# A change to a kernel

A Trainium2 kernel in raw Bass. Each change is traced through the code before it is run; then its result is given, and at the end why.

## The inputs

From the reference program:

~~~python
D_MODEL = 2048
BATCH = 1
SEQ = 256
DEPTH = 1
HEAD_DIM = 128
N_MLSTM_HEADS = D_MODEL // 2 // HEAD_DIM
N_RET_HEADS = D_MODEL // 2 // HEAD_DIM
D_MLSTM = N_MLSTM_HEADS * HEAD_DIM
D_RET = N_RET_HEADS * HEAD_DIM
D_MIX = D_MLSTM + D_RET
D_PROJ = 4 * D_MLSTM + 2 * N_MLSTM_HEADS + 4 * D_RET
CHUNK = 128
CONV_WIDTH = 4
ROPE_BASE = 10000.0
D_FF = -(-(8 * D_MODEL) // (3 * 256)) * 256
NORM_EPS = 1e-6
kernel_name = "hybrid_mlstm_retention_sandwich_block"
SPLITS = list(np.cumsum([D_MLSTM, D_MLSTM, D_MLSTM, D_MLSTM, N_MLSTM_HEADS, N_MLSTM_HEADS, D_RET, D_RET, D_RET]))
_drawn_inputs = setup_inputs
def setup_inputs(seed: int = 0) -> dict:
    key = jax.random.key(seed)
    ks = jax.random.split(key, 20)
    f32 = jnp.float32
    def nrm(k, shape, scale):
        return jax.random.normal(k, shape, f32) * scale
    def gain(k, shape):
        return 1.0 + 0.02 * jax.random.normal(k, shape, f32)
    x = jax.random.normal(ks[0], (BATCH, SEQ, D_MODEL), f32)
    start = jax.random.randint(ks[1], (BATCH, 1), 0, 1024, dtype=jnp.int32)
    positions = (start + jnp.arange(SEQ, dtype=jnp.int32)[None, :]).astype(jnp.int32)
    b_fgate = jnp.linspace(3.0, 6.0, N_MLSTM_HEADS, dtype=f32)[None, :] + nrm(ks[7], (DEPTH, N_MLSTM_HEADS), 0.01)
    return {
        "x": x,
        "positions": positions,
        "g_mix_pre": gain(ks[2], (DEPTH, D_MODEL)),
        "w_in": nrm(ks[3], (DEPTH, D_MODEL, D_PROJ), D_MODEL ** -0.5),
        "conv_w": nrm(ks[4], (DEPTH, CONV_WIDTH, 2 * D_MLSTM), CONV_WIDTH ** -0.5),
        "conv_b": nrm(ks[5], (DEPTH, 2 * D_MLSTM), 0.02),
        "b_igate": nrm(ks[6], (DEPTH, N_MLSTM_HEADS), 0.1),
        "b_fgate": b_fgate,
        "g_mlstm_head": gain(ks[8], (DEPTH, D_MLSTM)),
        "g_ret_head": gain(ks[9], (DEPTH, D_RET)),
        "w_out": nrm(ks[10], (DEPTH, D_MIX, D_MODEL), D_MIX ** -0.5),
        "g_mix_post": gain(ks[11], (DEPTH, D_MODEL)),
        "g_ffn_pre": gain(ks[12], (DEPTH, D_MODEL)),
        "w_gate": nrm(ks[13], (DEPTH, D_MODEL, D_FF), D_MODEL ** -0.5),
        "w_up": nrm(ks[14], (DEPTH, D_MODEL, D_FF), D_MODEL ** -0.5),
        "w_down": nrm(ks[15], (DEPTH, D_FF, D_MODEL), D_FF ** -0.5),
        "g_ffn_post": gain(ks[16], (DEPTH, D_MODEL)),
    }
def setup_inputs(seed=0):
    import zlib
    import numpy as np
    out = dict(_drawn_inputs(seed))
    spreads = {}
    factors = {'conv_b': 2.695,
     'b_igate': 148.377,
     'g_mlstm_head': 57.431,
     'g_ret_head': 48.551,
     'g_mix_post': 3.541,
     'g_ffn_pre': 3.496,
     'g_ffn_post': 53.543}
    for name, (base, spread) in spreads.items():
        noise = np.random.default_rng([zlib.crc32(name.encode()), seed]).standard_normal(out[name].shape)
        drawn = base * np.exp(spread * noise) if base else spread * noise
        out[name] = __import__('jax').numpy.asarray(drawn.astype(out[name].dtype))
    for name, factor in factors.items():
        out[name] = (out[name] * factor).astype(out[name].dtype)
    return out
~~~

## The kernel

This version passes the check below. Parts that the changes do not touch are left out, as marked.

~~~python
import math
from contextlib import ExitStack
import numpy as np
import concourse.bass as bass
from concourse import mybir
ALU = mybir.AluOpType
ACT = mybir.ActivationFunctionType
F32 = mybir.dt.float32
F32R = mybir.dt.float32r
I32 = mybir.dt.int32
P = 128
SEQ = 256
D = 2048
HD = 128
HEADS = 8
DH = HEADS * HD
D_FF = 5632
KT = D // P
KF = D_FF // P
TT = SEQ // P
CONV = 4
EPS = 1e-6
SCALE = HD ** -0.5
COL_RET = 4 * DH + 2 * HEADS
SUB = 1024
RAW_CHUNKS = 4
AHEAD = 4
R_V = 0
R_IN = R_V + 4
R_OUT = R_IN + 12
R_FF = R_OUT + 4
FF_GROUPS = D_FF // 512
FF_FIRST = 8 * (R_FF + 2)
SEVEN = (2, 4, 6)
class Plan:
    def __init__(self, units):
        self.units = units
        self.size = [4 if kind == "S" else 2 for kind in units]
        self.base = [sum(self.size[:n]) for n in range(len(units) + 1)]
        self.subs = self.base[-1]
        self.after_seven = self.base[units.rindex("S") + 1]
# ... lines 42 to 51 stand in the diff
E_OUT = E_IN + 24
E_FF = E_OUT + 4
E_DOWN = E_FF
# ... lines 55 to 59 left out
LOG_GAMMA = [math.log(1.0 - 2.0 ** (-5.0 - h)) for h in range(HEADS)]
S_SQ, S_VAR, S_SD, S_RSTD = 0, 2, 4, 6
S_PSQ, S_PSUM, S_PBIAS, S_PSD, S_PRSTD = 8, 16, 18, 20, 22
# ... lines 63 to 76 stand in the diff
    return R_IN + 3 * group + 2
X_PIECES = (slice(0, 1024), slice(1024, 2048))
SPLIT_TILES = 4
# ... lines 80 to 83 left out
def head_at(rnd, s, first):
    for group in range(4):
        n, odd = divmod(8 * (rnd - gate_round(group)) + s - first, 2)
# ... lines 87 to 92 left out
FREE = (2, 4, 6, 8)
# ... lines 94 to 98 left out
    rnd, s = rnd - (lag > s), (s - lag) % 8
    if R_IN <= rnd < R_OUT:
        order = wide_order(rnd)
        ends = [order.index((u, 3)) for u in range(2)] if order else (3, 7)
# ... lines 103 to 105 left out
def hybrid_layer(nc, x, positions, g_mix_pre, w_in, conv_w, conv_b, b_igate, b_fgate, g_mlstm_head,
                 g_ret_head, w_out, g_mix_post, g_ffn_pre, w_gate, w_up, w_down, g_ffn_post,
                 inv_freq, out):
    with ExitStack() as ctx:
        def sb(name, shape, dt=F32, stack=ctx):
            return stack.enter_context(nc.sbuf_tensor(name, shape, dt))
        def sem(name):
            return ctx.enter_context(nc.semaphore(name))
        raw = sb("raw", [P, RAW_CHUNKS, 2 * SUB])
        w_hi = sb("w_hi", [P, AHEAD, SUB], F32R)
        w_lo = sb("w_lo", [P, AHEAD, SUB], F32R)
        resid = sb("resid", [P, TT, D])
        columns = sb("columns", [P, 2, P])
        ident, coef = columns[:, 0, :], columns[:, 1, :]
        stat = sb("stat", [P, S_HEAD + 2 * S_HEAD_COLS])
# ... lines 121 to 166 left out
        sb("two_tiles", [P, 2, 2 * SEQ], stack=spare)
        part = sb("part", [P, 4, 512], stack=spare)
        spare.close()
# ... lines 170 to 183 stand in the diff
            if j == 2:
                return s_third[:, 1, 0:2, :], s_third[:, 1, 2:4, :]
            return s_lo12(j), s_lo34[:, j]
        def seven_blocks(piece, q):
            blocks = raw[:, q, :].rearrange("p (a c) -> p a c", c=512)
            return (blocks[:, 1:3, :], blocks[:, 3:4, :], blocks[:, 0::2, :], blocks[:, 1::2, :])[piece]
        def slot_blocks(w, slot, piece):
            return w[:, slot, :].rearrange("p (a c) -> p a c", c=512)[:, 0:1 if piece == 1 else 2, :]
# ... lines 192 to 199 left out
        bank = ctx.enter_context(nc.psum_tensor("bank", [P, 8, 512], F32))
        B_S, B_PV, B_T = 4, 5, 7
# ... lines 202 to 204 left out
        def raw_sub(rnd, s):
            order = wide_order(rnd)
            if order:
                u, q = order[s]
                return q, raw[:, q, :].rearrange("p (k c) -> p k c", c=512)[:, :, 256 * u:256 * u + 256]
            return s // 2, raw[:, s // 2, (s % 2) * SUB:(s % 2 + 1) * SUB]
        def part_of(w, rnd, s):
            part = w[:, s % AHEAD, :]
# ... lines 213 to 216 left out
            return bank[:, 4 + h // 2, (h % 2) * SEQ:(h % 2 + 1) * SEQ]
        def pv_out(a):
# ... lines 219 to 224 stand in the diff
        t2_ready = sem("t2_ready")
        t14_ready = sem("t14_ready")
        p1_out = sem("p1_out")
        part_step = sem("part_step")
        part_done = sem("part_done")
        up_sum = sem("up_sum")
        gate_sum = sem("gate_sum")
        raw_full = [sem(f"raw_full{n}") for n in range(RAW_CHUNKS)]
        hi_done = sem("hi_done")
        lo_done = sem("lo_done")
        sub_done = sem("sub_done")
        acc_free = sem("acc_free")
# ... lines 237 to 246 left out
        sq_done = sem("sq_done")
        var_ready = sem("var_ready")
        bias_ready = sem("bias_ready")
        sd_ready = sem("sd_ready")
        resid_ready = sem("resid_ready")
# ... lines 252 to 286 left out
        tile_full = sem("tile_full")
# ... lines 288 to 296 left out
        ff_lo = sem("ff_lo")
# ... lines 298 to 303 left out
        V_POST2 = V_NORM2 + 1
# ... lines 305 to 308 left out
        Q_POST2 = Q_NORM2 + TT
        CHUNKS = 4
        OUT_PARTS = 4
        def pair_of(group, part, u):
            return 4 * group + 2 * part + u
        block = ctx.enter_context(nc.Block())
        @block.sync
        def _(sp):
            def load(rnd, q, src, wait=True, free=FREE, counted=None):
                if wait:
                    sp.wait_ge(lo_done, (8 * rnd if counted is None else counted) - 8 + free[q])
                k = src.shape[1]
                sp.dma_start(raw[:, q, :].rearrange("p (k c) -> p k c", k=k), src)\
                  .then_inc(raw_full[q], 16)
            def rows(w, k0, n, col, width):
                return w[k0 * P:(k0 + n) * P, bass.ds(col, width)].rearrange("(k p) c -> p k c", p=P)
# ... lines 325 to 354 left out
            with sp.Fori(0, 2) as kind:
                with sp.Fori(0, 2) as half:
                    for n, part in enumerate((0, 1, 3)):
                        for q in range(4):
                            col = COL_RET * kind + 512 * half + part * DH
# ... lines 360 to 367 left out
            with sp.Fori(1, 4) as g:
                for q in range(4):
                    load(g + R_OUT, q, rows(w_out, 4 * q, 4, 512 * g, 512))
# ... lines 371 to 381 stand in the diff
            for n in range(4):
                unit_rows(1, n, FF_FIRST - 8 + FREE[n])
            with sp.Fori(1, FF_GROUPS - 1) as i:
                second_half(i)
# ... lines 386 to 395 stand in the diff
                    cols = slice(c * D // OUT_PARTS, (c + 1) * D // OUT_PARTS)
                    sp.dma_start(out[0, t * P:(t + 1) * P, cols], resid[:, t, cols]).then_inc(stored, 16)
            sp.wait_ge(stored, 16 * TT * OUT_PARTS)
        @block.gpsimd
        def _(pool):
# ... lines 401 to 419 left out
            for h in range(HEADS):
                pool.wait_ge(decay_ready, HEADS + h + 1)
                for c in (0, 2):
                    block_ = decay[:, h, c * P:(c + 1) * P]
                    ins = pool.affine_select(block_, block_, [[1, P]], ALU.is_ge, 0.0, base=0,
                                             channel_multiplier=-1)
# ... lines 426 to 447 stand in the diff
                act.activation(stat[:, S_SPARE + 1:S_SPARE + 2], stat[:, S_SPARE:S_SPARE + 1], ACT.Sqrt)
            def hi(rnd, s, first=False):
                if first:
# ... lines 451 to 453 left out
                if not first:
                    act.wait_ge(raw_full[chunk], 16 * (rnd + 1))
# ... lines 456 to 460 left out
            def ahead(rnd, s):
                act.wait_ge(sub_done, 8 * rnd + s + 1)
                hi(rnd, s + AHEAD)
# ... lines 464 to 620 left out
            def squares(pair, g, t, count, dump=B_S):
                act.wait_ge(sq_done, count + TT * g + t)
                act.activation(bank[:, dump, :], acc(pair)[:, t, :], ACT.Square,
                               accum_out=stat[:, S_PSQ + 4 * t + g:S_PSQ + 4 * t + g + 1])\
                   .then_inc(sq_done, 1)
            def post_root(t, count, norm):
                last_root(stat[:, S_PSD + t:S_PSD + t + 1], t, 3, count + TT * 3 + t + 1, TT + norm)
            def last_squares(t, subs, results, count, dump, pair):
                if t == 0:
                    act.wait_ge(tile_full, results)
                else:
                    act.wait_ge(sub_done, subs)
                squares(pair, 3, t, count, dump)
                post_root(t, count, results)
# ... lines 635 to 678 left out
            def gate_silu(i):
                for t in range(TT):
                    act.wait_ge(gate_sum, 2 * i + (t - 1))
                    act.activation(part[:, 2 * t, :], part[:, 2 * t, :], ACT.Silu,
                                   scale=stat[:, S_RSTD + t:S_RSTD + t + 1]).then_inc(silu_done, 1)
            def turned_hi(i, b0):
                act.wait_ge(ffT_full, i + 1)
                for b in range(2):
                    act.activation(ffT[:, bass.ds(4 * i + 2 * b, 2), 0:SEQ],
                                   bank[:, b0 + b, :].rearrange("p (k c) -> p k c", c=SEQ),
                                   ACT.Copy).then_inc(ff_hi, 1)
            for s in range(AHEAD, 8):
                ahead(R_FF, s)
                if s in (4, 5):
                    act.wait_ge(resid_ready, TT * CHUNKS)
                    act.activation(mixed[:, s - 4, :], resid[:, s - 4, :], ACT.Square,
                                   accum_out=stat[:, S_SQ + s - 4:S_SQ + s - 3]).then_inc(sq_done, 1)
                if s == 6:
                    root(stat[:, S_SD:S_SD + 2], stat[:, S_VAR:S_VAR + 2], 2 * HEADS + 1)
            for s in range(AHEAD):
                ahead(R_FF + 1, s)
                if s == 0:
# ... lines 701 to 730 stand in the diff
                    if m == 1 and not first:
                        first_product(i - 1, FULL, c0)
                    unit_hi(i, odd, plan, m)
                    if m == 0 and first:
                        act.wait_ge(s_summed, 3)
                        for j in range(3):
                            act.activation(s_upper(j), s_sum[:, j], ACT.Copy).then_inc(s_rounded, 1)
# ... lines 738 to 741 left out
            ff_group(1, True, first=True)
            with act.Fori(1, FF_GROUPS // 2) as j:
# ... lines 744 to 775 stand in the diff
            def link(ins):
                steps[0] += 1
                ins.then_inc(dve_step, 1)
                dve.wait_ge(dve_step, steps[0])
            def lo(rnd, s):
                rnd, s = rnd + s // 8, s % 8
                dve.wait_ge(hi_done, 8 * rnd + s + 1)
# ... lines 783 to 1044 left out
            def emptied(pair, dst, gain, g, squares0):
                for t in range(TT):
                    dve.wait_ge(sq_done, squares0 + TT * g + t + 1)
                    ins = dve.tensor_tensor(dst[:, t, 512 * g:512 * (g + 1)], acc(pair)[:, t, :],
# ... lines 1049 to 1056 left out
            def last_columns(dst, gain, squares0, t, sd_count, pair):
                dve.wait_ge(sq_done, squares0 + TT * 3 + t + 1)
                link(dve.tensor_tensor(dst[:, t, 3 * 512:D], acc(pair)[:, t, :], gain[:, 3 * 512:D],
                                       ALU.mult))
                dve.wait_ge(sd_ready, sd_count + t)
                link(dve.reciprocal(stat[:, S_PRSTD + t:S_PRSTD + t + 1],
                                    stat[:, S_PSD + t:S_PSD + t + 1]))
            def add_result(src, t, c0, c1):
                dve.scalar_tensor_tensor(resid[:, t, c0:c1], src[:, t, c0:c1],
                                         stat[:, S_PRSTD + t:S_PRSTD + t + 1], resid[:, t, c0:c1],
                                         ALU.mult, ALU.add).then_inc(resid_ready, 1)
# ... lines 1068 to 1113 left out
            def token_norms():
                dve.wait_ge(sq_done, Q_NORM2 + TT)
                dve.tensor_scalar(stat[:, S_VAR:S_VAR + 2], stat[:, S_SQ:S_SQ + 2], 1.0 / D, EPS,
                                  ALU.mult, ALU.add).then_inc(var_ready, 1)
                dve.wait_ge(sd_ready, V_NORM2)
                dve.reciprocal(stat[:, S_RSTD:S_RSTD + 2], stat[:, S_SD:S_SD + 2]).then_inc(norm2_ready, 1)
            def first_gated():
                dve.wait_ge(sub_done, FF_FIRST)
                for t in range(TT):
                    dve.wait_ge(silu_done, t + 1)
# ... lines 1124 to 1139 stand in the diff
                    dve.wait_ge(silu_done, 2 * i + (t + 1))
                    dve.scalar_tensor_tensor(ff(t), ff(t), stat[:, S_RSTD + t:S_RSTD + t + 1],
                                             part[:, 2 * t, :], ALU.mult, ALU.mult).then_inc(ff_ready, 1)
            def turned_lo(i, b0):
                for b in range(2):
                    dve.wait_ge(ff_hi, 2 * i + (b + 1))
                    two_tiles = ffT[:, bass.ds(4 * i + 2 * b, 2), :]
                    dve.tensor_tensor(two_tiles[:, :, SEQ:2 * SEQ],
                                      bank[:, b0 + b, :].rearrange("p (k c) -> p k c", c=SEQ),
                                      two_tiles[:, :, 0:SEQ].bitcast(F32), ALU.subtract).then_inc(ff_lo, 1)
            def seven_sums(j):
# ... lines 1151 to 1159 left out
                dve.tensor_tensor(s_sum[:, j, 3], a12, s_sum[:, j, 1], ALU.subtract).then_inc(s_summed, 1)
            def seven_lo(j):
                dve.wait_ge(s_rounded, j + 1)
                dve.wait_ge(sub_done, FF_FIRST - 8 + SEVEN[j] + 1)
                for dst, n in zip(s_lower(j), (0, 2)):
                    dve.tensor_tensor(dst, s_sum[:, j, n:n + 2], s_upper(j)[:, n:n + 2].bitcast(F32),
# ... lines 1166 to 1188 stand in the diff
                dve.tensor_tensor(u4, p1, p6, ALU.add).then_inc(part_step, 1)
                dve.wait_ge(part_step, 2 * i - 1)
                dve.tensor_tensor(u3, u4, p7, ALU.add).then_inc(part_step, 1)
                dve.wait_ge(part_step, 2 * i)
                dve.tensor_tensor(u4, u4, p5, ALU.add).then_inc(part_done, 1)
                dve.tensor_tensor(x, u3, p5, ALU.add).then_inc(part_done, 1)
            def ff_group(i, odd, plan=FULL, first=False):
                c0, s0 = sum_banks(odd)
# ... lines 1197 to 1222 left out
            ff_group(1, True, first=True)
            with dve.Fori(1, FF_GROUPS // 2) as j:
# ... lines 1225 to 1263 stand in the diff
                return pe.matmul(out_, lhsT, rhs, start=start, stop=stop, skip_group_check=True)
            def transposed(src, t, b, bank_of):
# ... lines 1266 to 1271 left out
            def sub_columns(rnd, s, act_T, pair, quarter):
                pe.wait_ge(lo_done, 8 * rnd + s + 1)
                slot = s % AHEAD
# ... lines 1275 to 1300 left out
            def sub_tokens(count, slot, act_T, pair, k0, last, tiles=range(TT), w_hi=w_hi, w_lo=w_lo):
                pe.wait_ge(lo_done, count)
                for j in range(2):
                    k, w = k0 + j, slice(512 * j, 512 * (j + 1))
                    for t in tiles:
# ... lines 1306 to 1308 left out
                        mm(bank[:, 2 * pair + t, :], hi_x, w_lo[:, slot, w], False, False)
                        ins = mm(bank[:, 2 * pair + t, :], lo_x, w_hi[:, slot, w], False, k == last)
# ... lines 1311 to 1323 stand in the diff
            def value_products(e, k, t):
                pe.wait_ge(lo_done, 16 * e + k + 1)
                slot = k % AHEAD
# ... lines 1327 to 1519 left out
            for s in range(AHEAD, 8):
                pe.wait_ge(xT_lo, KT + 2 * T0_TILES + 2 * (s - AHEAD) + 2)
                ff_sub(0, 0, s)
            pe.wait_ge(acc_free, E_FF + 2)
            for s in range(8):
                ff_sub(0, 1, s)
            def products(b, act_hi, act_lo, slot, c, first):
                w = slice(512 * c, 512 * (c + 1))
# ... lines 1528 to 1582 stand in the diff
def kernel(**inputs):
    import concourse.bacc as bacc
# ... lines 1585 to 1601 left out
~~~

## The check

Each version is built for the chip and then run in the instruction-level simulator with its race detector on. The run must end, and the outputs must be finite and agree with the reference within bounds. A version can fail by a data race, a semaphore race, a deadlock, NaN or inf, wrong values, a read of memory that it has not written, or a refusal by the build. The simulator fills memory that was never written with NaN and refuses most reads of bytes that still belong to an earlier tile. The race detector takes semaphore waits and drains, with what follows from them, as order. Queue order serves between TensorE's matmuls and transposes, except in the row-tile case below; on another engine it does not order a compute instruction's write after an earlier compute instruction's read, whatever the distance. It also counts as data races, when nothing orders them, two engines on one PSUM bank and 32-partition quadrant, reads included; two matmuls from different row tiles of one tiling mode into one bank and quadrant; and two Pool instructions in which different Q7 cores both read or both write the same 16 partitions, the cores being counted from each operand's start partition. A wait on an engine's compute instruction covers its earlier compute instructions. Most reads of SBUF or PSUM bytes last written under another tensor's name are refused, padding included.

## Change 1, to the kernel above

~~~diff
--- before.py
+++ after.py
@@ -42,10 +42,12 @@
         self.pieces = [(n, piece) for n in range(len(units)) for piece in range(self.size[n])]
 FULL = Plan("RRSRSRSR")
 FINAL = Plan("RRSRSRRR")
+DOWN = Plan("RRSRSRSRSRSRSRSRSRSRRR")
+LAST_HALF = Plan(DOWN.units)
+LAST_HALF.pieces[-4:] = [(20, 0), (21, 0), (20, 1), (21, 1)]
+DOWN_SEVEN = [n for n in range(KF // 2) if DOWN.units[n] == "S"]
 DOWN_FIRST = FF_FIRST + (FF_GROUPS - 2) * FULL.subs + FINAL.subs
-R_DOWN = R_FF + 2 * FF_GROUPS
-DOWN_SUBS = KF // 2
-N_SUBS = DOWN_FIRST + 4 * DOWN_SUBS
+N_SUBS = DOWN_FIRST + 2 * DOWN.subs
 SPLIT_OUT = AHEAD
 T0_TILES = 8
 E_IN = 2
@@ -63,14 +65,28 @@
 S_SPARE = 24
 S_HEAD, S_HEAD_COLS = 32, 16
 H_DEN, H_RECIP, H_SQ, H_VAR, H_SD, H_RSTD, H_SCALE = range(0, 14, 2)
+def down_half(i):
+    return i - FF_GROUPS if isinstance(i, int) and i >= FF_GROUPS else None
 def ff_base(i):
+    if down_half(i) is not None:
+        return DOWN_FIRST + DOWN.subs * down_half(i)
     return FULL.subs * i + (FF_FIRST - FULL.subs)
+def chunk_of(i, n):
+    return (n if down_half(i) is None else KF // 2 * down_half(i) + n) % 4
+def up_arrived(i, n):
+    if down_half(i) is not None:
+        return 16 * (2 * FF_GROUPS - 1 + (KF // 2 * down_half(i) + n) // 4)
+    return 32 * i + 16 * (n // 4 - 1)
+def sums_index(i, n):
+    if down_half(i) is not None:
+        return 3 * FF_GROUPS - 4 + len(DOWN_SEVEN) * down_half(i) + DOWN_SEVEN.index(n)
+    return 3 * i + (SEVEN.index(n) - 3)
 def sum_banks(odd):
     return (4, 0) if odd else (0, 4)
-def ff_slot(odd, m):
+def ff_slot(i, odd, m):
+    if down_half(i) is not None:
+        return (ff_base(i) + m) % AHEAD
     return (m + (0 if odd else FULL.subs)) % AHEAD
-def down_slot(n):
-    return (DOWN_FIRST + n) % AHEAD
 def event_of(rnd, unit):
     return E_IN + 2 * (rnd - R_IN) + unit
 def gate_round(group):
@@ -170,14 +186,20 @@
         ffn = ExitStack()
         ffT = sb("ffT", [P, KF, 2 * SEQ], F32R, stack=ffn)
         last = ExitStack()
-        ff_out = sb("ff_out", [P, TT, D], stack=last)
+        ff_out = sb("ff_out", [P, TT, D // 2], stack=last)
         g_post2 = sb("g_post2", [P, D], stack=last)
+        down_part = sb("down_part", [P, 4, 512], stack=last)
+        d_ops = sb("d_ops", [P, 2, 2, 4, P], F32R, stack=last)
+        d_whole = sb("d_whole", [P, 2, SEQ], stack=last)
+        d_sum = sb("d_sum", [P, 4, P], stack=last)
         last.close()
         h2T = sb("h2T", [P, KT, 2 * SEQ], F32R, stack=ffn)
         s_hi = sb("s_hi", [P, 2, 4, P], F32R, stack=ffn)
         ctx.callback(ffn.close)
-        def ff(t):
-            return part[:, 2 * t + 1, :]
+        def parts(i):
+            return part if down_half(i) is None else down_part
+        def ff(t, i=0):
+            return parts(i)[:, 2 * t + 1, :]
         def s_upper(j):
             return s_hi[:, j] if j < 2 else s_third[:, 0]
         def s_lower(j):
@@ -219,6 +241,9 @@
             return bank[:, B_PV + a % 2, 0:TT * (HD + 1)].rearrange("p (t c) -> p t c", t=TT)
         raw_up = [sem(f"raw_up{n}") for n in range(RAW_CHUNKS)]
         s_summed = sem("s_summed")
+        d_step = sem("d_step")
+        d_rounded = sem("d_rounded")
+        d_ready = sem("d_ready")
         s_rounded = sem("s_rounded")
         s_ready = sem("s_ready")
         t3_ready = sem("t3_ready")
@@ -371,11 +396,13 @@
             for n, w in enumerate((w_gate, w_up)):
                 for q in range(4):
                     load(R_FF + n, q, rows(w, 4 * q, 4, 0, 512))
-            def unit_rows(i, n, freed):
+            def unit_rows(i, n, freed, sources=None):
                 sp.wait_ge(lo_done, freed)
-                for w, half, full in ((w_up, 0, raw_up), (w_gate, 1, raw_full)):
-                    sp.dma_start(raw[:, n % 4, SUB * half:SUB * (half + 1)].rearrange("p (k c) -> p k c", k=2),
-                                 rows(w, 2 * n, 2, 512 * i, 512)).then_inc(full[n % 4], 16)
+                q = chunk_of(i, n)
+                up, gate = sources or ((w_up, 512 * i), (w_gate, 512 * i))
+                for (w, col), half, full in ((up, 0, raw_up), (gate, 1, raw_full)):
+                    sp.dma_start(raw[:, q, SUB * half:SUB * (half + 1)].rearrange("p (k c) -> p k c", k=2),
+                                 rows(w, 2 * n, 2, col, 512)).then_inc(full[q], 16)
             def second_half(i):
                 for n in range(4, 8):
                     unit_rows(i, n, ff_base(i) + FULL.base[n - 3])
@@ -386,10 +413,12 @@
                 for n in range(4):
                     unit_rows(i + 1, n, ff_base(i) + FULL.base[n + 5])
             second_half(FF_GROUPS - 1)
-            for n in range(4 * KF // 4):
-                g, k = divmod(n, KF // 4)
-                load(R_DOWN + n // 4, n % 4, rows(w_down, 4 * k, 4, 512 * g, 512),
-                     counted=DOWN_FIRST + 8 * (n // 4))
+            ends = [ff_base(FF_GROUPS - 1) + FINAL.base[n + 1] for n in range(4, 8)]
+            for half, (up_col, gate_col) in enumerate(((512, 0), (1024, 1536))):
+                i = FF_GROUPS + half
+                ends += [ff_base(i) + DOWN.base[n + 1] for n in range(KF // 2)]
+                for n in range(KF // 2):
+                    unit_rows(i, n, ends[KF // 2 * half + n], ((w_down, up_col), (w_down, gate_col)))
             for t in range(TT):
                 for c in range(OUT_PARTS):
                     sp.wait_ge(resid_ready, TT * CHUNKS + OUT_PARTS * t + c + 1)
@@ -426,22 +455,44 @@
                 ins.then_inc(masked, 1)
             pool.wait_ge(probs_ready, 2 * HEADS)
             pool.dma_start(g_post1[:], g_mix_post[0:1, :].partition_broadcast(P)).then_inc(post_in, 16)
-            def weight_sums(i, j):
-                n = SEVEN[j]
-                b12, b22, b11, b21 = (raw[:, n % 4, 512 * c:512 * (c + 1)] for c in range(4))
-                pool.wait_ge(raw_up[n % 4], 32 * i + 16 * (n // 4 - 1))
+            def weight_sums(i, n, plan, between=None):
+                q, made = chunk_of(i, n), sums_index(i, n)
+                b12, b22, b11, b21 = (raw[:, q, 512 * c:512 * (c + 1)] for c in range(4))
+                pool.wait_ge(raw_up[q], up_arrived(i, n))
                 pool.tensor_tensor(b12, b22, b12, ALU.subtract).then_inc(t3_ready, 1)
-                pool.wait_ge(t2_ready, 3 * i + (j - 2))
+                if between:
+                    between()
+                pool.wait_ge(t2_ready, made + 1)
                 pool.tensor_tensor(b22, b22, b11, ALU.subtract).then_inc(t14_ready, 1)
-                pool.wait_ge(lo_done, ff_base(i) + (FULL.base[n] + 2))
+                pool.wait_ge(lo_done, ff_base(i) + (plan.base[n] + 2))
                 pool.tensor_tensor(b21, b21, b11, ALU.subtract).then_inc(t14_ready, 1)
             with pool.Fori(1, FF_GROUPS - 1) as i:
-                for j in range(3):
-                    weight_sums(i, j)
-            for j in range(2):
-                weight_sums(FF_GROUPS - 1, j)
+                for n in SEVEN:
+                    weight_sums(i, n, FULL)
+            for n in SEVEN[:2]:
+                weight_sums(FF_GROUPS - 1, n, FINAL)
             pool.wait_ge(sub_done, DOWN_FIRST)
             pool.dma_start(g_post2[:], g_ffn_post[0:1, :].partition_broadcast(P)).then_inc(post_in, 16)
+            def token_sums(d, n):
+                a11, a21 = d_whole[:, 0, 0:P], d_whole[:, 0, P:SEQ]
+                a12, a22 = d_whole[:, 1, 0:P], d_whole[:, 1, P:SEQ]
+                if d:
+                    pool.wait_ge(d_step, 5 * d)
+                    pool.wait_ge(d_ready, d)
+                pool.tensor_tensor(d_whole[:], ffT[:, 2 * n:2 * n + 2, 0:SEQ].bitcast(F32),
+                                   ffT[:, 2 * n:2 * n + 2, SEQ:2 * SEQ].bitcast(F32), ALU.add).then_inc(d_step, 1)
+                pool.wait_ge(d_step, 5 * d + 1)
+                pool.tensor_tensor(d_sum[:, 0], a21, a22, ALU.add).then_inc(d_step, 1)
+                pool.tensor_tensor(d_sum[:, 2], a11, a21, ALU.subtract).then_inc(d_step, 1)
+                pool.wait_ge(d_step, 5 * d + 2)
+                pool.tensor_tensor(d_sum[:, 1], d_sum[:, 0], a11, ALU.subtract).then_inc(d_step, 1)
+                pool.wait_ge(d_step, 5 * d + 4)
+                pool.tensor_tensor(d_sum[:, 3], a12, d_sum[:, 1], ALU.subtract).then_inc(d_step, 1)
+            pool.wait_ge(ff_lo, 2 * FF_GROUPS - 2)
+            for half in range(2):
+                for c, n in enumerate(DOWN_SEVEN):
+                    d = len(DOWN_SEVEN) * half + c
+                    weight_sums(FF_GROUPS + half, n, DOWN, between=lambda: token_sums(d, n))
         @block.scalar
         def _(act):
             def square_root_table():
@@ -701,30 +752,29 @@
                     first_silu()
             def unit_hi(i, odd, plan, m):
                 n, piece = plan.pieces[m]
-                q, arrived = n % 4, 16 * (n // 4)
+                q, slot, arrived = chunk_of(i, n), ff_slot(i, odd, m), up_arrived(i, n)
                 act.wait_ge(sub_done, ff_base(i) + (m - 3))
                 if plan.units[n] == "R":
                     if piece == 0:
-                        act.wait_ge(raw_up[q], 32 * i + (arrived - 16))
+                        act.wait_ge(raw_up[q], arrived)
                     else:
-                        act.wait_ge(raw_full[q], 32 * i + (arrived + 16 * (R_FF + 1)))
-                    act.activation(w_hi[:, ff_slot(odd, m), :], raw[:, q, SUB * piece:SUB * (piece + 1)],
+                        act.wait_ge(raw_full[q], arrived + 16 * (R_FF + 2))
+                    act.activation(w_hi[:, slot, :], raw[:, q, SUB * piece:SUB * (piece + 1)],
                                    ACT.Copy).then_inc(hi_done, 1)
                     return
-                j = SEVEN.index(n)
                 if piece == 0:
-                    act.wait_ge(raw_up[q], 32 * i + (arrived - 16))
-                    act.wait_ge(raw_full[q], 32 * i + (arrived + 16 * (R_FF + 1)))
+                    act.wait_ge(raw_up[q], arrived)
+                    act.wait_ge(raw_full[q], arrived + 16 * (R_FF + 2))
                 elif piece == 2:
-                    act.wait_ge(t3_ready, 3 * i + (j - 2))
-                    act.wait_ge(t2_ready, 3 * i + (j - 2))
+                    act.wait_ge(t3_ready, sums_index(i, n) + 1)
+                    act.wait_ge(t2_ready, sums_index(i, n) + 1)
                 elif piece == 3:
-                    act.wait_ge(t14_ready, 6 * i + (2 * j - 4))
-                act.activation(slot_blocks(w_hi, ff_slot(odd, m), piece), seven_blocks(piece, q),
+                    act.wait_ge(t14_ready, 2 * sums_index(i, n) + 2)
+                act.activation(slot_blocks(w_hi, slot, piece), seven_blocks(piece, q),
                                ACT.Copy).then_inc(hi_done, 1)
             def first_product(i, plan, s0):
                 act.wait_ge(sub_done, ff_base(i) + plan.after_seven)
-                act.activation(part[:, 0, :], bank[:, s0 + 2, :], ACT.Copy).then_inc(p1_out, 1)
+                act.activation(parts(i)[:, 0, :], bank[:, s0 + 2, :], ACT.Copy).then_inc(p1_out, 1)
             def ff_group(i, odd, plan=FULL, first=False):
                 c0, s0 = sum_banks(odd)
                 for m in range(plan.subs):
@@ -744,32 +794,43 @@
                 ff_group(2 * j, False)
                 ff_group(2 * j + 1, True)
             ff_group(FF_GROUPS - 1, False, FINAL)
-            def ahead(r, s):
-                act.wait_ge(sub_done, 8 * r + (DOWN_FIRST + s + 1))
-                r, s = r + (s + AHEAD) // 8, (s + AHEAD) % 8
-                act.wait_ge(raw_full[s // 2], 16 * r + 16 * (R_DOWN + 1))
-                act.activation(w_hi[:, down_slot(s), :], raw_sub("down", s)[1], ACT.Copy).then_inc(hi_done, 1)
-            for s in range(-AHEAD, 8):
-                if s == -3:
-                    first_product(FF_GROUPS - 1, FINAL, 4)
-                ahead(0, s)
-                if s == -1:
-                    gate_silu(FF_GROUPS - 1)
-                if s == 1:
-                    turned_hi(FF_GROUPS - 1, 0)
-                    square_root_table()
-            for g in range(4):
-                full, end = divmod(DOWN_SUBS * (g + 1) - 1, 8)
-                with act.Fori(max(3 * g, 1), full) as r:
-                    for s in range(8):
-                        ahead(r, s)
-                for s in range(8 if g < 3 else 8 - AHEAD):
-                    ahead(full, s)
-                    if s == end:
-                        for t in range(TT):
-                            squares(2 + g % 2, g, t, Q_POST2, 0)
-            for t in range(TT):
-                last_squares(t, N_SUBS, 2, Q_POST2, 0, 3)
+            def square_dump(i, t, g):
+                return bank[:, 4, :] if i > FF_GROUPS else ff_out[:, t, 512 * g:512 * (g + 1)]
+            def sum_squares(i, block_, g):
+                for t in range(TT):
+                    act.wait_ge(up_sum if block_ else gate_sum, 2 * i + (t - 1))
+                    if Q_POST2 + TT * g + t > Q_POST2:
+                        act.wait_ge(sq_done, Q_POST2 + TT * g + t)
+                    act.activation(square_dump(i, t, g),
+                                   down_part[:, 2 * t + block_, :], ACT.Square,
+                                   accum_out=stat[:, S_PSQ + 4 * t + g:S_PSQ + 4 * t + g + 1])\
+                       .then_inc(sq_done, 1)
+                    if g == 3:
+                        post_root(t, Q_POST2, 2)
+            def down_group(half, plan):
+                i, odd = FF_GROUPS + half, half == 0
+                c0, s0 = sum_banks(odd)
+                for m in range(plan.subs):
+                    if m == 1:
+                        first_product(i - 1, DOWN if half else FINAL, c0)
+                    unit_hi(i, odd, plan, m)
+                    n, piece = plan.pieces[m]
+                    if plan.units[n] == "S" and piece == 1:
+                        d = len(DOWN_SEVEN) * half + DOWN_SEVEN.index(n)
+                        act.wait_ge(d_step, 5 * d + 5)
+                        act.activation(d_ops[:, d % 2, 0], d_sum[:], ACT.Copy).then_inc(d_rounded, 1)
+                    if m == 3 and half == 0:
+                        gate_silu(i - 1)
+                    if m == 5 and half == 0:
+                        turned_hi(i - 1, s0)
+                        square_root_table()
+                    if m in (5, 7) and half == 1:
+                        sum_squares(i - 1, m // 7, m // 7)
+            down_group(0, DOWN)
+            down_group(1, LAST_HALF)
+            first_product(FF_GROUPS + 1, DOWN, 4)
+            sum_squares(FF_GROUPS + 1, 1, 2)
+            sum_squares(FF_GROUPS + 1, 0, 3)
         @block.vector
         def _(dve):
             steps = [0]
@@ -1124,16 +1185,18 @@
                     dve.scalar_tensor_tensor(ff(t), acc(1)[:, t, :],
                                              stat[:, S_RSTD + t:S_RSTD + t + 1], ff(t),
                                              ALU.mult, ALU.mult).then_inc(ff_ready, 1)
-            def up_sums(i, plan, c0):
+            def up_sums(i, plan, c0, subs=None):
                 dve.wait_ge(part_done, 2 * i)
-                dve.wait_ge(sub_done, ff_base(i) + (plan.subs - 1))
+                dve.wait_ge(sub_done, ff_base(i) + (subs or plan.subs - 1))
                 for t in range(TT):
-                    dve.tensor_tensor(ff(t), ff(t), bank[:, c0 + 2 + t, :], ALU.add).then_inc(up_sum, 1)
+                    dve.tensor_tensor(ff(t, i), ff(t, i), bank[:, c0 + 2 + t, :], ALU.add).then_inc(up_sum, 1)
+            def gate_sum_of(i, t, c0):
+                gate = parts(i)[:, 2 * t, :]
+                dve.tensor_tensor(gate, gate, bank[:, c0 + t, :], ALU.add).then_inc(gate_sum, 1)
             def gate_sums(i, plan, c0):
                 dve.wait_ge(sub_done, ff_base(i) + plan.subs)
                 for t in range(TT):
-                    dve.tensor_tensor(part[:, 2 * t, :], part[:, 2 * t, :], bank[:, c0 + t, :],
-                                      ALU.add).then_inc(gate_sum, 1)
+                    gate_sum_of(i, t, c0)
             def gated(i):
                 dve.wait_ge(up_sum, 2 * i)
                 for t in range(TT):
@@ -1166,23 +1229,22 @@
                                       ALU.subtract).then_inc(s_ready, 1)
             def unit_lo(i, odd, plan, m):
                 n, piece = plan.pieces[m]
-                q, slot = n % 4, ff_slot(odd, m)
+                q, slot = chunk_of(i, n), ff_slot(i, odd, m)
                 dve.wait_ge(hi_done, ff_base(i) + (m + 1))
                 if plan.units[n] == "R":
                     dve.tensor_tensor(w_lo[:, slot, :], raw[:, q, SUB * piece:SUB * (piece + 1)],
                                       w_hi[:, slot, :].bitcast(F32), ALU.subtract).then_inc(lo_done, 1)
                     return
-                j = SEVEN.index(n)
                 dve.tensor_tensor(slot_blocks(w_lo, slot, piece), seven_blocks(piece, q),
                                   slot_blocks(w_hi, slot, piece).bitcast(F32), ALU.subtract)\
                    .then_inc(lo_done, 1)
                 if piece == 0:
                     dve.wait_ge(lo_done, ff_base(i) + (m + 1))
-                    dve.wait_ge(t3_ready, 3 * i + (j - 2))
+                    dve.wait_ge(t3_ready, sums_index(i, n) + 1)
                     dve.tensor_tensor(raw[:, q, 1024:1536], raw[:, q, 0:512], raw[:, q, 1024:1536], ALU.add)\
                        .then_inc(t2_ready, 1)
             def partial_sums(i, plan, s0):
-                p1, u4, u3, x = (part[:, c, :] for c in range(4))
+                p1, u4, u3, x = (parts(i)[:, c, :] for c in range(4))
                 p7, p5, p6 = bank[:, s0, :], bank[:, s0 + 1, :], bank[:, s0 + 3, :]
                 dve.wait_ge(sub_done, ff_base(i) + plan.after_seven)
                 dve.wait_ge(p1_out, i)
@@ -1225,39 +1287,66 @@
                 ff_group(2 * j, False)
                 ff_group(2 * j + 1, True)
             ff_group(FF_GROUPS - 1, False, FINAL)
-            def down_lo(r, s):
-                r, s = r + s // 8, s % 8
-                dve.wait_ge(hi_done, 8 * r + (DOWN_FIRST + s + 1))
-                dve.tensor_tensor(w_lo[:, down_slot(s), :], raw_sub("down", s)[1],
-                                  w_hi[:, down_slot(s), :].bitcast(F32), ALU.subtract).then_inc(lo_done, 1)
-            for s in range(-AHEAD, 8):
-                if s == -3:
-                    partial_sums(FF_GROUPS - 1, FINAL, 4)
-                if s == -2:
-                    up_sums(FF_GROUPS - 1, FINAL, 0)
-                if s == -1:
-                    gate_sums(FF_GROUPS - 1, FINAL, 0)
-                if s == 0:
-                    gated(FF_GROUPS - 1)
-                down_lo(0, s + AHEAD)
-                if s == 1:
-                    turned_lo(FF_GROUPS - 1, 0)
-            for g in range(4):
-                full, end = divmod(DOWN_SUBS * (g + 1) - 1, 8)
-                with dve.Fori(max(3 * g, 1), full) as r:
-                    for s in range(8):
-                        down_lo(r, s + AHEAD)
-                for s in range(8 if g < 3 else 8 - AHEAD):
-                    down_lo(full, s + AHEAD)
-                    if s == end:
-                        if g == 0:
+            def gained(i, block_, g, waited=True):
+                for t in range(TT):
+                    dve.wait_ge(sq_done, Q_POST2 + TT * g + t + 1)
+                    block = down_part[:, 2 * t + block_, :]
+                    dst = block if i > FF_GROUPS else ff_out[:, t, 512 * g:512 * (g + 1)]
+                    ins = dve.tensor_tensor(dst, block, g_post2[:, 512 * g:512 * (g + 1)], ALU.mult)
+                ins.then_inc(acc_free, 1)
+                if g == 2:
+                    squares_so_far = stat[:, S_PSQ:S_PSQ + 4 * TT].rearrange("p (t g) -> p t g", t=TT)
+                    link(dve.tensor_reduce(stat[:, S_PSUM:S_PSUM + TT], squares_so_far[:, :, 0:3],
+                                           mybir.AxisListType.X, ALU.add))
+                    dve.tensor_scalar(stat[:, S_PBIAS:S_PBIAS + TT], stat[:, S_PSUM:S_PSUM + TT],
+                                      1.0 / D, EPS, ALU.mult, ALU.add).then_inc(bias_ready, 1)
+            def down_group(half, plan):
+                i, odd = FF_GROUPS + half, half == 0
+                c0, s0 = sum_banks(odd)
+                for m in range(plan.subs):
+                    if m == 1:
+                        partial_sums(i - 1, DOWN if half else FINAL, c0)
+                    if m == 2:
+                        up_sums(i - 1, DOWN if half else FINAL, s0)
+                    if m == 3:
+                        gate_sums(i - 1, DOWN if half else FINAL, s0)
+                    if m == 4 and half == 0:
+                        gated(i - 1)
+                    unit_lo(i, odd, plan, m)
+                    n, piece = plan.pieces[m]
+                    if plan.units[n] == "S" and piece == 1:
+                        d = len(DOWN_SEVEN) * half + DOWN_SEVEN.index(n)
+                        dve.wait_ge(d_rounded, d + 1)
+                        dve.tensor_tensor(d_ops[:, d % 2, 1], d_sum[:], d_ops[:, d % 2, 0].bitcast(F32),
+                                          ALU.subtract).then_inc(d_ready, 1)
+                    if m == 5 and half == 0:
+                        turned_lo(i - 1, s0)
+                    if m in (6, 8) and half == 1:
+                        if m == 6:
                             dve.wait_ge(post_in, 32)
-                        emptied(2 + g % 2, ff_out, g_post2, g, Q_POST2)
+                        gained(i - 1, m // 8, m // 8)
+            down_group(0, DOWN)
+            down_group(1, LAST_HALF)
+            partial_sums(FF_GROUPS + 1, DOWN, 4)
+            up_sums(FF_GROUPS + 1, LAST_HALF, 0, DOWN.subs - 2)
+            gained(FF_GROUPS + 1, 1, 2)
             dve.wait_ge(acc_free, E_DOWN + 4 + 1)
             for t in range(TT):
-                last_columns(ff_out, g_post2, Q_POST2, t, V_POST2, 3)
-                for c in range(OUT_PARTS):
-                    add_result(ff_out, t, c * D // OUT_PARTS, (c + 1) * D // OUT_PARTS)
+                if t == 0:
+                    dve.wait_ge(tile_full, 2)
+                else:
+                    dve.wait_ge(sub_done, N_SUBS)
+                gate_sum_of(FF_GROUPS + 1, t, 0)
+            for t in range(TT):
+                dve.wait_ge(sq_done, Q_POST2 + TT * 3 + t + 1)
+                link(dve.tensor_tensor(down_part[:, 2 * t, :], down_part[:, 2 * t, :], g_post2[:, 1536:D], ALU.mult))
+                dve.wait_ge(sd_ready, V_POST2 + t)
+                link(dve.reciprocal(stat[:, S_PRSTD + t:S_PRSTD + t + 1], stat[:, S_PSD + t:S_PSD + t + 1]))
+                for c, result in enumerate((ff_out[:, t, 0:512], ff_out[:, t, 512:1024],
+                                            down_part[:, 2 * t + 1, :], down_part[:, 2 * t, :])):
+                    cols = slice(512 * c, 512 * (c + 1))
+                    dve.scalar_tensor_tensor(resid[:, t, cols], result, stat[:, S_PRSTD + t:S_PRSTD + t + 1],
+                                             resid[:, t, cols], ALU.mult, ALU.add).then_inc(resid_ready, 1)
         @block.tensor
         def _(pe):
             def mm(out_, lhsT, rhs, start, stop):
@@ -1311,13 +1400,6 @@
                 if TT - 1 in tiles:
                     ins.then_inc(sub_done, 1)
                 return ins
-            def last_subs(rnd, first, subs, act_T, pair):
-                for t in range(TT):
-                    for s in range(first, subs):
-                        ins = sub_tokens(rnd + s + 1, (rnd + s) % AHEAD, act_T, pair, 2 * s,
-                                         2 * subs - 1, (t,))
-                    if t == 0:
-                        ins.then_inc(tile_full, 1)
             def keep_clock(products, b):
                 for _ in range(products):
                     mm(bank[:, b, 0:P], probs[:, 0:P], probs[:, 0:P], True, True)
@@ -1528,55 +1610,74 @@
                 mm(bank[:, b, :], act_hi, w_hi[:, slot, w], first, False)
                 mm(bank[:, b, :], act_hi, w_lo[:, slot, w], False, False)
                 return mm(bank[:, b, :], act_lo, w_hi[:, slot, w], False, False)
-            def seven_products(i, odd, plan, n, c0, s0):
-                j, k, first = SEVEN.index(n), 2 * n, n == SEVEN[0]
+            def seven_piece(i, odd, plan, m, c0, s0):
+                n, piece = plan.pieces[m]
+                k, slot = 2 * n, ff_slot(i, odd, m)
+                half = down_half(i)
+                first = n == (SEVEN if half is None else DOWN_SEVEN)[0]
+                turned_act = h2T if half is None else ffT
                 def tokens(t, c):
-                    return (h2T[:, k + c, t * P:(t + 1) * P], h2T[:, k + c, SEQ + t * P:SEQ + (t + 1) * P])
-                lo12, lo34 = s_lower(j)
-                s1, s2, s3, s4 = ((s_upper(j)[:, c, :], (lo12, lo34)[c // 2][:, c % 2, :]) for c in range(4))
-                for piece, pair in enumerate((((c0 + 2, s4, False), (s0 + 2, tokens(0, 0), first)),
-                                              ((c0, tokens(0, 1), False),),
-                                              ((s0, s3, first), (s0 + 3, s2, first)),
-                                              ((s0 + 1, s1, first), (c0 + 1, tokens(1, 1), False)))):
-                    m = plan.base[n] + piece
-                    pe.wait_ge(lo_done, ff_base(i) + (m + 1))
-                    if first and piece == 2:
-                        pe.wait_ge(ff_lo, 2 * i)
-                    for c, (b, operand, new_) in enumerate(pair):
-                        ins = products(b, *operand, ff_slot(odd, m), c, new_)
-                    ins.then_inc(sub_done, 1)
+                    return (turned_act[:, k + c, t * P:(t + 1) * P],
+                            turned_act[:, k + c, SEQ + t * P:SEQ + (t + 1) * P])
+                if half is None:
+                    j = SEVEN.index(n)
+                    s1, s2, s3, s4 = ((s_upper(j)[:, c, :], s_lower(j)[c // 2][:, c % 2, :]) for c in range(4))
+                else:
+                    d = len(DOWN_SEVEN) * half + DOWN_SEVEN.index(n)
+                    s1, s2, s3, s4 = ((d_ops[:, d % 2, 0, c, :], d_ops[:, d % 2, 1, c, :]) for c in range(4))
+                    if piece == 0:
+                        pe.wait_ge(d_ready, d + 1)
+                pe.wait_ge(lo_done, ff_base(i) + (m + 1))
+                if first and piece == 2:
+                    pe.wait_ge(ff_lo, 2 * i if half != 1 else 2 * FF_GROUPS)
+                pair = (((c0 + 2, s4, False), (s0 + 2, tokens(0, 0), first)), ((c0, tokens(0, 1), False),),
+                        ((s0, s3, first), (s0 + 3, s2, first)),
+                        ((s0 + 1, s1, first), (c0 + 1, tokens(1, 1), False)))[piece]
+                for c, (b, operand, new_) in enumerate(pair):
+                    ins = products(b, *operand, slot, c, new_)
+                ins.then_inc(sub_done, 1)
             def ff_group(i, odd, plan=FULL, first=False):
                 c0, s0 = sum_banks(odd)
                 if not first:
                     pe.wait_ge(part_done, 2 * i - 2)
-                for n, kind in enumerate(plan.units):
-                    if kind == "R":
-                        for piece in range(2):
-                            m = plan.base[n] + piece
-                            sub_tokens(ff_base(i) + (m + 1), ff_slot(odd, m), h2T, c0 // 2 + 1 - piece, 2 * n,
-                                       KT - 1)
-                            if m == 1:
-                                turned_ff(i - 1, s0)
+                for m, (n, piece) in enumerate(plan.pieces):
+                    if plan.units[n] == "R":
+                        sub_tokens(ff_base(i) + (m + 1), ff_slot(i, odd, m), h2T, c0 // 2 + 1 - piece, 2 * n, KT - 1)
+                        if m == 2:
+                            turned_ff(i - 1, s0)
                     else:
-                        if n == SEVEN[0]:
+                        if n == SEVEN[0] and piece == 0:
                             pe.wait_ge(*((s_ready, 6) if first else (ff_ready, 2 * i)))
-                        seven_products(i, odd, plan, n, c0, s0)
+                        seven_piece(i, odd, plan, m, c0, s0)
             ff_group(1, True, first=True)
             with pe.Fori(1, FF_GROUPS // 2) as j:
                 ff_group(2 * j, False)
                 ff_group(2 * j + 1, True)
             ff_group(FF_GROUPS - 1, False, FINAL)
-            pe.wait_ge(part_done, 2 * FF_GROUPS - 2)
-            for g in range(4):
-                pe.wait_ge(acc_free, E_DOWN + g + 1)
-                for s in range(DOWN_SUBS if g < 3 else DOWN_SUBS - AHEAD):
-                    n = DOWN_SUBS * g + s
-                    if g == 0:
-                        pe.wait_ge(ff_lo, s + 1)
-                    sub_tokens(DOWN_FIRST + n + 1, down_slot(n), ffT, 2 + g % 2, 2 * s, KF - 1)
-                    if g == 0 and s == 1:
-                        turned_ff(FF_GROUPS - 1, 0)
-            last_subs(DOWN_FIRST + 3 * DOWN_SUBS, DOWN_SUBS - AHEAD, DOWN_SUBS, ffT, 3)
+            def down_group(half, plan):
+                i, odd = FF_GROUPS + half, half == 0
+                c0, s0 = sum_banks(odd)
+                pe.wait_ge(part_done, 2 * i - 2)
+                for m in range(plan.subs - 2 * half):
+                    n, piece = plan.pieces[m]
+                    if plan.units[n] == "R":
+                        if n == KF // 2 - 4:
+                            pe.wait_ge(ff_lo, 2 * FF_GROUPS)
+                        sub_tokens(ff_base(i) + (m + 1), ff_slot(i, odd, m), ffT, c0 // 2 + 1 - piece, 2 * n, KF - 1)
+                        if m == 2 and half == 0:
+                            turned_ff(i - 1, s0)
+                    else:
+                        if n == DOWN_SEVEN[0] and piece == 0:
+                            pe.wait_ge(gate_sum, 2 * i - 2)
+                        seven_piece(i, odd, plan, m, c0, s0)
+            down_group(0, DOWN)
+            down_group(1, LAST_HALF)
+            for t in range(TT):
+                for m in (DOWN.subs - 2, DOWN.subs - 1):
+                    i, n = FF_GROUPS + 1, LAST_HALF.pieces[m][0]
+                    ins = sub_tokens(ff_base(i) + (m + 1), ff_slot(i, False, m), ffT, 0, 2 * n, KF - 1, (t,))
+                if t == 0:
+                    ins.then_inc(tile_full, 1)
 _INS = ["x", "positions", "g_mix_pre", "w_in", "conv_w", "conv_b", "b_igate", "b_fgate",
         "g_mlstm_head", "g_ret_head", "w_out", "g_mix_post", "g_ffn_pre", "w_gate", "w_up", "w_down",
         "g_ffn_post"]
~~~

### Trace

1. The hunks in order.
- Constants: `DOWN` has 22 units, `LAST_HALF` reorders its last four pieces, and `N_SUBS` changes.
- Helpers `chunk_of`, `up_arrived`, `sums_index` and `ff_slot` give raw chunks, thresholds and weight slots.
- SBUF: `ff_out` is halved; `down_part`, `d_ops`, `d_whole` and `d_sum` are laid over `h2T` and `s_hi`. New semaphores are `d_step`, `d_rounded`, `d_ready`.
- sp loads `w_down` as up/gate halves into `raw`.
- Pool: `weight_sums` is generalised and `token_sums` added.
- act: `first_product`, `sum_squares` and `down_group` use `down_part`, `ff_out` and bank 4.
- dve: `gained`, `down_group` and a new tail. PE: `last_subs` is removed, `seven_piece` and `down_group` added, and `turned_ff` moves to m == 2.

2. Counts. `FULL.subs` is 22, `FINAL.subs` 20, `DOWN.subs` 9*4+13*2 = 62. `FF_FIRST` = 176, so `DOWN_FIRST` = 176+198+20 = 394, `ff_base(11)` = 394, `ff_base(12)` = 456, `N_SUBS` = 518. PE's increments are 62, then 60, then the two t = 1 calls of the tail: 394+124 = 518. Slots: group 10 ends at 393 (slot 1), and group 11 starts at 394 (slot 2). Continuous.

3. Arrivals. Before the down part each `raw_up` chunk has 20 increments, and each `raw_full` 22+20 = 42. For i = 11, n = 0, `up_arrived` is 16*21, and the gate threshold adds 16*22 to give 16*43. For half 1, n = 0 the load index is 22: chunk 2, threshold 16*26, the chunk's sixth down load after loads 2, 6, 10, 14, 18. Correct. Loads wait on `ends`, whose entry k is the last lo of load k-4; the first four use `FINAL.base` 5 to 8. Chunks freed by the reordered last units are never loaded again.

4. Weight sums. Groups 1 to 9 make 27 and group 10 makes 2, so 29. `sums_index(11, 2)` = 33-4 = 29, waited as 30; the first of half 1 is 38, waited as 39. The `t14_ready` threshold 2*index+2 needs both pool writes. The in-place order b12, T2, b22, b21 is unchanged, with `plan.base[n] + 2` guarding b21.

5. Overlay. In bytes per partition: 8192 (`ff_out`) + 8192 + 8192 + 8192 (`d_ops`) + 2048 + 2048 = 36864. `h2T` is 32768 and `s_hi` 4096, also 36864, so the peak does not grow. Could a new tensor be written while PE still reads `h2T` or `s_hi`? Pool first passes `pool.wait_ge(sub_done, DOWN_FIRST)`, the end of the last such read. act's first `d_ops` write follows `d_step`, hence the same wait; `down_part` and `ff_out` begin in half 1, after sub 450. Each is written before its first read.

6. `token_sums`. Its greatest n is 18, reading `ffT` tiles 36 and 37. Tiles below 40 are complete at `ff_lo` 20, which is waited. For each d the increments are whole, S1, S3, S2, S4; the waits 5d+1, 5d+2, 5d+4 cover each input. Rewriting `d_whole` waits 5d; rewriting `d_sum` waits `d_ready` d, which dve raises after act's `d_rounded` and its own read. Every operand is in SBUF and starts at partition 0, so Pool is legal and the cores keep their own partitions. The Trainium skill's GPSIMD reference says consecutive Pool instructions are no barrier between cores; here semaphores order each dependence anyway. The blocks a11, a21 (k tile 0) and a12, a22 (k tile 1) give S1..S4 in the order `seven_piece` reads.

7. Reuse of `d_ops[:, d % 2]`. act writes it at piece 1 of unit n after `sub_done` reaches m-3. The previous user of that slot is unit n-4 (or n = 16 of half 0 for d = 9), at least 12 subs back. Closed for both hi and lo, since dve follows `d_rounded`.

8. Does PE's `pe.wait_ge(d_ready, d + 1)` at piece 0 deadlock? At m = 4 it needs dve to finish lo 5 and the d split. hi 5 needs only `sub_done` base+2, already made. act needs `d_step` 5d+5, from Pool, which needs the loaded chunk and `d_ready` d. `token_sums` runs before Pool's `t2_ready` wait. No cycle. In half 0 act's m = 3 silu and dve's m = 4 `gated` need nothing later from PE; `turned_ff` after sub 2 precedes act's m = 5 `turned_hi`. In the ordinary groups the move from m = 1 to m = 2 costs one sub whose lo needs no transpose. The hidden position of `turned_hi` there is unseen.

9. PSUM. Group 11 has c0 = 4, s0 = 0. PE waits `part_done` 20 before banks 4 to 7, which also covers act's bank 6 read through `p1_out`. Before S products on banks 0 to 3 it waits `gate_sum` 20 (up sums are earlier on dve) and, before piece 2, `ff_lo` 22 for the transposes in banks 0 and 1. Group 12 swaps banks and waits `part_done` 22 and `gate_sum` 22. The line `if n == KF // 2 - 4` tests n = 18, an S unit, so its wait never fires. Are tiles 40 to 43 then read unguarded? No: the first seven unit already waited `ff_lo` 22.

10. Final PSUM accesses. act dumps squares into bank 4 for i = 12 only after `up_sum` 23, and `up_sums` itself waits `part_done` 24, after the partial reads. With `LAST_HALF` the up columns finish after 60 subs, matching `DOWN.subs - 2`; dve then reads banks 2 and 3 while PE writes 0 and 1. For t = 0, `tile_full` 2 frees bank 0 while PE works on bank 1; for t = 1 dve waits 518.

11. `down_part` reuse. act's second `first_product` writes block 0 after sub 456+56; that sub needs a `lo_done` that dve issued after `gained(11, ...)`. dve's own rewrites of the other blocks have the same cross-engine chain, so queue order is not relied on. Squares are read under `up_sum`/`gate_sum` and blocks overwritten after `sq_done`. `ff_out` dumps by act precede dve's writes through `sq_done`.

12. Tail. Half 0 gate is column group 0 and up is 1; half 1 up is 2 and gate is 3, as `sum_squares`, `gained` and the result tuple use. `acc_free` gains three, as the replaced code did, meeting the unchanged wait. Squares of groups 0 to 2 are complete before the reduce; `post_root` keeps count 2. Four results per tile match sp's `resid_ready` counts.

13. The removed `last_subs` incremented `tile_full`, whose final threshold 2 shows an earlier increment in lines left out. Whether those lines call `last_subs` cannot be seen, and no printed line does.

14. No printed line yields a fault. The riskiest new access is Pool's overwrite of `s_hi` by `d_whole`, closed by `pool.wait_ge(sub_done, DOWN_FIRST)`, with `d_sum` reuse closed by `pool.wait_ge(d_ready, d)`. The residual risk is the unseen lines. The forecast is a pass.

Verdict before the run: it passes the check (chance of passing: 83 in 100).

### Result

The version passed the check.

## Why change 1 passed

A near version failed with a data race:

~~~text
PsumBankConflict: PSUM bank conflict (core 0): Activation WRITE(bank) and the earlier PE WRITE(bank) both use PSUM bank 7, partitions 0-31, and nothing orders them: the earlier instruction is PE instruction #5217 and engine Activation is only synchronized with PE instructions through #5202.
Prior Instruction I-9067 :  PE Matmult out=[dt.float32@bank_set+3584:[[4096, 128], [1, 512]]] in=[dt.float32r@w_hi_set+2560:[[4096, 128], [1, 512]], dt.float32r@d_ops_set+1664:[[2048, 128], [1, 128]]] start_tensor_calc=False stop_tensor_calc=False tile_size=(128, 128) tile_position=(0, 0)  update:S[sub_done]++1
[cut]
~~~

From that version to this one:

~~~diff
--- before.py
+++ after.py
@@ -795,6 +795,6 @@
                 ff_group(2 * j + 1, True)
             ff_group(FF_GROUPS - 1, False, FINAL)
-            def square_dump(i):
-                return bank[:, 4 if i == FF_GROUPS + 1 else 7, :]
+            def square_dump(i, t, g):
+                return bank[:, 4, :] if i > FF_GROUPS else ff_out[:, t, 512 * g:512 * (g + 1)]
             def sum_squares(i, block_, g):
                 for t in range(TT):
@@ -802,5 +802,5 @@
                     if Q_POST2 + TT * g + t > Q_POST2:
                         act.wait_ge(sq_done, Q_POST2 + TT * g + t)
-                    act.activation(square_dump(i),
+                    act.activation(square_dump(i, t, g),
                                    down_part[:, 2 * t + block_, :], ACT.Square,
                                    accum_out=stat[:, S_PSQ + 4 * t + g:S_PSQ + 4 * t + g + 1])\
@@ -1401,11 +1401,4 @@
                     ins.then_inc(sub_done, 1)
                 return ins
-            def last_subs(rnd, first, subs, act_T, pair):
-                for t in range(TT):
-                    for s in range(first, subs):
-                        ins = sub_tokens(rnd + s + 1, (rnd + s) % AHEAD, act_T, pair, 2 * s,
-                                         2 * subs - 1, (t,))
-                    if t == 0:
-                        ins.then_inc(tile_full, 1)
             def keep_clock(products, b):
                 for _ in range(products):
~~~

The easiest place to break is the scratch output of `sum_squares` for group 11, which act runs at m = 5 and m = 7 while PE fills banks for group 12. There `sum_banks` gives c0 = 0 and s0 = 4, so piece 2 of unit 2 writes S2 products to `s0 + 3`, bank 7.

The near version dumped those squares in bank 7. The message's operands fit m = 6: `w_hi` offset 2560 is slot 2, right half, and 462 mod 4 is 2; `d_ops` offset 1664 is buffer 1, low part, S2, so d = 9. At m = 7 act has waited only for `ff_base(i) + (m - 3)` = 460. Counting 6 products for m = 4, 3 for m = 5 and 6 for m = 6 back from #5217 gives #5202, the end of m = 3: exactly the message's synchronization point. The second call is therefore the likely one.

The message states the deciding rule, as do the check and the Trainium skill's PSUM page: two engines on one bank and quadrant need an order.

Now `ff_out[:, t, 512 * g:512 * (g + 1)]` takes the dump, and `gained` overwrites it after `sq_done`. Group 12 keeps bank 4, safe because `up_sums` waits `part_done` 24 and PE's tail writes only banks 0 and 1.

On a chip. No chip run of this version is shown, and a pass in the simulator leaves that open.

The trace in hindsight. The forecast was right. Steps 9 to 11 decided it: bank roles, bank 4 after `up_sum` 23, and `ff_out` dumps before dve's writes. They never asked which bank would be unsafe for group 11's squares.

Step 7 is false in "at least 12 subs back": unit n-4 starts 12 subs before unit n, but its last read, piece 3, lies 10 before the write at piece 1. It also omits d = 10, whose predecessor is n = 18 of half 0. The wait to m-3 still covers both.

Steps 8 and 13 left doubts on hidden lines, `turned_hi`'s place and callers of `last_subs`; the pass settles both.

To carry over. When a discarded output is parked in a PSUM bank while PE runs ahead in the next group, list the banks that PE can write beyond the last `sub_done` count that engine waited for.
